# A change to a kernel

A Trainium2 kernel in Tile for eight cores. Each change is traced through the code before it is run; then its result is given, and at the end why.

## The inputs

From the reference program:

~~~python
D_MODEL = 1024
BATCH = 1
SEQ = 1024
DEPTH = 1
CHUNK = 64
D_MIX = D_MODEL
D_ATTN = D_MIX // 2
D_SSM = D_MIX - D_ATTN
HEAD_DIM = 64
N_Q_HEADS = D_ATTN // HEAD_DIM
N_KV_HEADS = 2
GQA_GROUP = N_Q_HEADS // N_KV_HEADS
D_KV = N_KV_HEADS * HEAD_DIM
WINDOW = 128
WINDOW_CHUNKS = WINDOW // CHUNK
SSM_GROUP_CH = 16
N_SSM_GROUPS = D_SSM // SSM_GROUP_CH
SSM_STATE = 64
D_IN_PROJ = D_ATTN + 2 * D_KV + D_SSM
D_FF = 2816
EPS = 1e-6
DT_MIN = 1e-3
DT_MAX = 1e-1
kernel_name = "hymba_swa_sink_s5_macaron"
~~~

The reference program's inputs, by name, type and shape, before any split over the cores:

~~~text
x: bfloat16 [1, 1024, 1024]
ff1_norm: bfloat16 [1, 1024]
ff1_w_gate: bfloat16 [1, 1024, 2816]
ff1_w_up: bfloat16 [1, 1024, 2816]
ff1_w_down: bfloat16 [1, 2816, 1024]
mix_norm: bfloat16 [1, 1024]
w_in: bfloat16 [1, 1024, 1280]
sink: bfloat16 [1, 8]
a_re: bfloat16 [1, 32, 64]
a_im: bfloat16 [1, 32, 64]
b_re: bfloat16 [1, 32, 64, 16]
b_im: bfloat16 [1, 32, 64, 16]
c_re: bfloat16 [1, 32, 16, 64]
c_im: bfloat16 [1, 32, 16, 64]
d_skip: bfloat16 [1, 512]
log_dt: bfloat16 [1, 32]
w_glu: bfloat16 [1, 512, 512]
b_glu: bfloat16 [1, 512]
attn_out_norm: bfloat16 [1, 512]
ssm_out_norm: bfloat16 [1, 512]
w_out: bfloat16 [1, 1024, 1024]
ff2_norm: bfloat16 [1, 1024]
ff2_w_gate: bfloat16 [1, 1024, 2816]
ff2_w_up: bfloat16 [1, 1024, 2816]
ff2_w_down: bfloat16 [1, 2816, 1024]
final_norm: bfloat16 [1024]
~~~

## The kernel

This version passes the check below. Parts that the changes do not touch are left out, as marked.

~~~python
import math
import numpy as np
import concourse.bass as bass
import concourse.tile as tile
from concourse import mybir
from concourse.kernels.custom_comms.operand import DstId, remote_transfer
from concourse.libnrt import (
    PhysicalAddress,
    TRN2_NUM_CORES_PER_NODE,
    get_dma_mask_from_physical,
    logical_to_physical_core_id,
)
F32 = mybir.dt.float32
BF16 = mybir.dt.bfloat16
ALU = mybir.AluOpType
ACT = mybir.ActivationFunctionType
AX = mybir.AxisListType
GROUPS = [list(range(8))]
EPS = 1e-6
D = 1024
KT = 8
NM = 11
DEPTH = 4
MAGIC = 12582912.0
TWO_PI = 6.2831845
NODE = TRN2_NUM_CORES_PER_NODE
SLOT_ALIKE = all(
# ... lines 28 to 67 left out
def input_shard_spec():
    g8 = ("core_a", "core_b", "hbm")
    return {
        "ff1_w_gate": (None, None, "hbm"),
        "ff1_w_up": (None, None, "hbm"),
        "ff1_w_down": (None, "hbm", None),
        "ff2_w_gate": (None, None, "hbm"),
        "ff2_w_up": (None, None, "hbm"),
# ... lines 76 to 85 left out
def kernel(tc, ins, outs):
# ... lines 87 to 89 left out
    from contextlib import ExitStack
    bf = ml_dtypes.bfloat16
    V, gp, sp, act = nc.vector, nc.gpsimd, nc.sync, nc.scalar
    ident_np = np.eye(128, dtype=np.float32)
    pe_ = np.arange(128)
    kc = np.arange(128)
    dist = np.abs((pe_ % 64)[:, None] - (kc[None, :] - 64)).astype(np.float32)
    slope = lambda c: 2.0 ** -(2 * c + pe_ // 64 + 1.0)
    bias_np = np.stack([-slope(c)[:, None] * dist for c in range(4)], 1).reshape(128, 512)
    pair_np = (pe_[:, None] % 64 == pe_[None, :] % 64).astype(np.float32)
    tau_np = np.tile(np.concatenate([np.arange(9), np.arange(7, -1, -1), np.arange(128)])[None].astype(np.float32), (128, 1))
    cst_np = np.concatenate([ident_np, bias_np, tau_np, pair_np], 1).astype(bf)
    flag_np = np.zeros((8, 1), np.float32)
    flag_np[0, 0] = -1e30
    c_cst = nc.inline_tensor(cst_np, name="c_cst")
    c_flag = nc.inline_tensor(flag_np, name="c_flag")
    with ExitStack() as es:
        wp = es.enter_context(tc.tile_pool(name="wp", bufs=1))
        cp = es.enter_context(tc.tile_pool(name="cp", bufs=1))
        wk = es.enter_context(tc.tile_pool(name="wk", bufs=1))
        sg_pool = es.enter_context(tc.tile_pool(name="sgp", bufs=2))
        PS = bass.MemoryType.PSUM
        pg_ = es.enter_context(tc.tile_pool(name="pg", bufs=2, space=PS))
        pd_ = es.enter_context(tc.tile_pool(name="pd", bufs=2, space=PS))
        pm_ = es.enter_context(tc.tile_pool(name="pm", bufs=4, space=PS))
        def mbank(shape, dt=F32, name="mb"):
            return pm_.tile(shape, dt, tag="m", name=name)
        def dbank():
            return pd_.tile([128, 512], F32, tag="d", name="db")
        def pt2(name, shape, dt=F32):
            return wk.tile(shape, dt, name=name)
        HF = [slice(0, 64), slice(64, 128)]
        OWN, PRT = HF
        mhalf = cp.tile([128, 1], F32, name="mhalf")
        V.memset(mhalf[:], -0.5)
        mone = cp.tile([128, 2], F32, name="mone")
        V.memset(mone[:], -1.0)
        wact = cp.tile([128, 1], F32, name="wact")
        junk = cp.tile([128, 512], BF16, name="junk")
        V.memset(junk[:], 0.0)
        def warm(n):
            ps = pg_.tile([128, 512], F32, tag="g", name="pw")
            for _ in range(n):
                nc.tensor.matmul(ps[:], junk[:, 0:128], junk[:], start=True, stop=True)
        def gain_bc(nm, src, ld, tag=None):
            t = cp.tile([128, D], BF16, name=nm, tag=tag or nm)
            ld(out=t[:], in_=src.partition_broadcast(128))
            return t
        def gain_half(nm, src, ld):
            t = cp.tile([128, 512], BF16, name=nm)
            for j in range(2):
                ld(out=t[HF[j], :], in_=src[j * 512:(j + 1) * 512].partition_broadcast(64))
            return t
        g1 = gain_bc("g1", ins["ff1_norm"][0], act.dma_start)
        cst = cp.tile([128, 913], BF16, name="cst")
        act.dma_start(out=cst[:], in_=c_cst[:])
        ident = cst[:, 0:128]
        TAU = cst[:, 640:785]
        pid_s = sp.partition_id()
        xin = [cp.tile([128, D], BF16, name="xin%d" % h) for h in range(2)]
        own_t = pid_s * 64
        prt_t = (pid_s // 2) * 128 + ((pid_s + 1) % 2) * 64
        def load_x(h):
            xh = ins["x"][0, 512 * h:512 * (h + 1), :]
            sp.dma_start(out=xin[h][OWN, :], in_=xh[bass.ds(own_t, 64), :])
            sp.dma_start(out=xin[h][PRT, :], in_=xh[bass.ds(prt_t, 64), :])
        xres = [cp.tile([128, 512], BF16, name="xres%d" % h) for h in range(2)]
        def load_xres(h):
            xh = ins["x"][0, 512 * h:512 * (h + 1), :]
            for j in range(2):
                sp.dma_start(out=xres[h][HF[j], :], in_=xh[bass.ds(own_t, 64), j * 512:(j + 1) * 512])
        stg = cp.tile([128, 83], BF16, name="stg")
        cl = cp.tile([32, 2, 128], BF16, name="cl")
        bglr = cp.tile([1, 512], BF16, name="bglr")
        flag = cp.tile([128, 1], F32, name="flag")
        def small_loads():
            gp.dma_start(out=stg[:, 2:4], in_=ins["a_im"][0].rearrange("(q g) p -> (g p) q", g=2))
            for g in range(2):
                gp.dma_start(out=stg[g * 64:(g + 1) * 64, 4:6], in_=ins["log_dt"][0].rearrange("(q g) -> g q", g=2)[g].partition_broadcast(64))
            gp.dma_start(out=stg[:, 0:2], in_=ins["a_re"][0].rearrange("(q g) p -> (g p) q", g=2))
            for k, nm in enumerate(("b_re", "b_im")):
                gp.dma_start(out=stg[:, 6 + 32 * k:38 + 32 * k].rearrange("p (q h) -> p q h", q=2), in_=ins[nm][0].rearrange("(q g) p h -> (g p) q h", g=2))
            yield
            for k, nm in enumerate(("c_re", "c_im")):
                for q in range(2):
                    gp.dma_start(out=cl[q * 16:(q + 1) * 16, k, :].rearrange("h (g p) -> h g p", g=2), in_=ins[nm][0, 2 * q:2 * q + 2].rearrange("g h p -> h g p"))
            for h in range(2):
                gp.dma_start(out=stg[h * 64:(h + 1) * 64, 70:71], in_=ins["d_skip"][0].rearrange("(c o) -> c o", o=1))
            gp.dma_start(out=stg[:, 71:75], in_=ins["attn_out_norm"][0].rearrange("(k p) -> p k", p=128))
            gp.dma_start(out=stg[:, 75:79], in_=ins["ssm_out_norm"][0].rearrange("(k p) -> p k", p=128))
            for e in range(2):
                gp.dma_start(out=stg[e * 64:(e + 1) * 64, 79:83], in_=ins["sink"][0].rearrange("(c e) -> e c", e=2)[e].partition_broadcast(64))
            gp.dma_start(out=bglr[:], in_=ins["b_glu"][:])
            pid_g = gp.partition_id()
            gp.dma_start(out=flag[:], in_=c_flag[bass.ds(pid_g, 1), :].partition_broadcast(128).rearrange("p a b -> p (a b)"))
            yield
        flight = []
        def paced(out, in_):
            i = sp.dma_start(out=out, in_=in_)
            if len(flight) >= DEPTH:
                tc.add_manual_dep(
                    i.ins, flight[-DEPTH].ins.name,
                    mybir.DependencyInfo(mybir.DependencyClass.Sync, mybir.DependencyReason.DATA),
                    reason="loads in flight")
            flight.append(i)
        def load_gu(wgd, wud):
            gs, us = [], []
            for i in range(6):
                w = 256 if i < 5 else 128
                g = wp.tile([128, KT, w], BF16, tag="ag%d" % i, name="wg%d" % i)
                u = wp.tile([128, KT, w], BF16, tag="au%d" % i, name="wu%d" % i)
                n = 2 if i < 5 else 1
                for t, d in ((g, wgd), (u, wud)):
                    v = d[0, :, i * 256:i * 256 + w].rearrange("(k p) f -> p k f", p=128)
                    for j in range(n):
                        ks = slice(j * KT // n, (j + 1) * KT // n)
                        paced(t[:, ks, :], v[:, ks, :])
                gs.append(g)
                us.append(u)
            return gs, us
        def load_d(wdd):
            ds_ = [wp.tile([128, 2 if i < 5 else 1, D], BF16, tag="ad%d" % i, name="wd%d" % i) for i in range(6)]
            for j in range(2):
                sl = slice(j * 512, (j + 1) * 512)
                for i in range(6):
                    n = 2 if i < 5 else 1
                    paced(ds_[i][:, :, sl], wdd[0, 2 * i * 128:(2 * i + n) * 128, sl].rearrange("(n p) d -> p n d", p=128))
            return ds_
        sl_ = small_loads()
        next(sl_)
        load_x(0)
        load_x(1)
        f1g, f1u = load_gu(ins["ff1_w_gate"], ins["ff1_w_up"])
        for h in range(2):
            load_xres(h)
        f1d = load_d(ins["ff1_w_down"])
        gmix = gain_half("gmix", ins["mix_norm"][0], paced)
        w_in = wp.tile([128, KT, 1280], BF16, name="w_in")
        w_out = wp.tile([128, KT, D], BF16, name="w_out")
        w_glu = wp.tile([128, 4, 512], BF16, name="w_glu")
        def load_k(t, src, lo, hi, step):
            v = src[0, :, lo:hi].rearrange("(k p) f -> p k f", p=128)
            for k in range(0, t.shape[1], step):
                paced(t[:, k:k + step, lo:hi], v[:, k:k + step, :])
        load_k(w_in, ins["w_in"], 768, 1280, 2)
        load_k(w_in, ins["w_in"], 512, 768, 4)
        load_k(w_in, ins["w_in"], 0, 512, 2)
        load_k(w_glu, ins["w_glu"], 0, 512, 2)
        load_k(w_out, ins["w_out"], 0, D, 1)
        def load_f2():
            g2 = gain_half("g2", ins["ff2_norm"][0], paced)
            f2g, f2u = load_gu(ins["ff2_w_gate"], ins["ff2_w_up"])
            f2d = load_d(ins["ff2_w_down"])
            gf = gain_half("gf", ins["final_norm"][:], paced)
            return g2, f2g, f2u, f2d, gf
        ones = cp.tile([128, 1], BF16, name="ones")
        V.memset(ones[:], 1.0 / 512)
        onesr = cp.tile([1, 64], BF16, name="onesr")
        V.memset(onesr[:], 1.0)
        def rstd_of(ss, rows, eps, name):
            e = wk.tile([128, 1], F32, name=name + "_e")
            r = wk.tile([128, 1], F32, name=name + "_r")
            if len(ss) == 2:
                V.scalar_tensor_tensor(e[rows], ss[0], eps, ss[1], ALU.add, ALU.add)
            else:
                V.tensor_scalar(e[rows], ss[0], eps, None, ALU.add)
            gp.tensor_tensor(r[rows], e[rows], mhalf[rows], ALU.pow)
            return r
        def norm_x():
            ss, xs, r = [], [], []
            for h in range(2):
                ss.append(wk.tile([128, 2], F32, name="x%d_ss" % h))
                xs.append(wk.tile([128, D], BF16, tag="xs%d" % h, name="x%d_xs" % h))
                V.scalar_tensor_tensor(xs[h][:, 0:512], xin[h][:, 0:512], 1.0 / D, xin[h][:, 0:512], ALU.mult, ALU.mult, accum_out=ss[h][:, 0:1])
                act.activation(xs[h][:, 512:1024], xin[h][:, 512:1024], ACT.Square, scale=1.0 / 32, accum_out=ss[h][:, 1:2])
                r.append(rstd_of([ss[h][:, 0:1], ss[h][:, 1:2]], slice(0, 128), EPS, "x%d" % h))
            for h in range(2):
                for i in range(2):
                    sl = slice(i * 512, (i + 1) * 512)
                    V.scalar_tensor_tensor(xs[h][:, sl], xin[h][:, sl], r[h][:], g1[:, sl], ALU.mult, ALU.mult)
            return xs
        pairs = cp.tile([128, 128], F32, name="pairs")
        def norm_sq(xt, h, name):
            ss = wk.tile([128, 1], F32, name=name + "_ss")
            ys = wk.tile([128, 512], BF16, tag="ys%d" % h, name=name + "_ys")
            act.activation(ys[:], xt[:], ACT.Square, scale=1.0 / 32, accum_out=ss[:])
            return ss, ys
        def norm_r(n, name):
            pss = mbank([128, 1])
            nc.tensor.matmul(pss[:], pairs[:], n[0][:], start=True, stop=True)
            return rstd_of([pss[:]], slice(0, 128), EPS, name)
        def norm_y(n, xt, r, gh):
            V.scalar_tensor_tensor(n[1][:], xt[:], r[:], gh[:], ALU.mult, ALU.mult)
            return n[1]
        def norm_own(xt, gh, h, name):
            n = norm_sq(xt, h, name)
            return norm_y(n, xt, norm_r(n, name), gh)
        def transpose_own(ys, dst):
            pt = mbank([128, 4, 128], BF16)
            for a in range(4):
                nc.tensor.transpose(pt[:, a, :], ys[:, a * 128:(a + 1) * 128], ident)
            pv = pt[:].rearrange("p a (b t) -> p a b t", b=2)
            act.copy(dst[:, 0:2], pv[:, 0:2])
            V.tensor_copy(dst[:, 2:4], pv[:, 2:4])
        def transpose_x(xs, dst, both):
            for i in range(2):
                pt = mbank([128, 4, 128], BF16)
                for k in range(4):
                    kt = i * 4 + k
                    nc.tensor.transpose(pt[:, k, :], xs[:, kt * 128:(kt + 1) * 128], ident)
                if i == 1 and both:
                    V.tensor_copy(dst[:, 4:8, :], pt[:])
                else:
                    act.copy(dst[:, 4 * i:4 * i + 4, :], pt[:])
        def gu(gs, us, xv, hT, i, bank=None):
            n = 2 if i < 5 else 1
            ps = mbank([128, 2, 2, 128]) if bank else pg_.tile([128, 2, 2, 128], F32, tag="g", name="ps")
            for b in range(n):
                for j, w in enumerate((gs, us)):
                    for kt in range(KT):
                        nc.tensor.matmul(ps[:, j, b, :], w[i][:, kt, b * 128:(b + 1) * 128], xv(kt), start=(kt == 0), stop=(kt == KT - 1))
            th = sg_pool.tile([128, 2, 128], F32, tag="th", name="th")
            act.activation(th[:, 0:n, :], ps[:, 0, 0:n, :], ACT.Tanh, scale=0.5)
            tm = sg_pool.tile([128, 2, 128], F32, tag="tm", name="tm")
            f2 = lambda ap: ap.rearrange("p b t -> p (b t)")
            V.scalar_tensor_tensor(f2(tm[:, 0:n, :]), f2(th[:, 0:n, :]), 1.0, f2(ps[:, 0, 0:n, :]), ALU.add, ALU.mult)
            V.tensor_tensor(hT[:, 2 * i:2 * i + n, :], tm[:, 0:n, :], ps[:, 1, 0:n, :], ALU.mult)
        X = [wk.tile([128, 512], F32, name="X%d" % h) for h in range(2)]
        T = [wk.tile([128, 512], F32, name="T%d" % h) for h in range(2)]
        def down_steps(ds_, hT, resid, h, snd):
            for j in range(2):
                sl = slice(j * 512, (j + 1) * 512)
                ps = dbank()
                for m in range(NM):
                    nc.tensor.matmul(ps[:], hT[:, m, :], ds_[m // 2][:, m % 2, sl], start=(m == 0), stop=(m == NM - 1))
                    if m == NM - 1:
                        act.copy(snd[PRT, sl], ps[PRT, :])
                    yield
                V.scalar_tensor_tensor(T[h][HF[j], :], ps[OWN, :], 0.25, resid[HF[j], :], ALU.mult, ALU.add)
                yield
        def take(gen, n):
            for _ in range(n):
                next(gen, None)
        def new_snd(h, name):
            return wk.tile([128, D], BF16, tag="xs%d" % h, name=name + "snd")
        def down(ds_, hT, resid, h, snd):
            for _ in down_steps(ds_, hT, resid, h, snd):
                pass
        def swap(snd, h):
            rcv = RCV[h]
            exch(tc, CX[0], [rcv[:]], lambda r: [(r ^ 1, snd[PRT, j * 512:(j + 1) * 512], rcv[HF[j], :], 8) for j in range(2)], 16)
        def join(h):
            V.scalar_tensor_tensor(X[h][:], RCV[h][:], 0.25, T[h][:], ALU.mult, ALU.add)
        def new_h2():
            return wk.tile([128, NM, 2, 128], BF16, tag="hT", name="hT2")
        khal = [wk.tile([128, 2, 64], BF16, name="khal%d" % h) for h in range(3)]
        vhal = [wk.tile([64, 128], BF16, name="vhal%d" % h) for h in range(3)]
        V.memset(khal[0][:], 0.0)
        V.memset(vhal[0][:], 0.0)
        RCV = [wk.tile([128, 512], BF16, name="rcv%d" % h) for h in range(2)]
        xTx = wk.tile([128, 2 * D], BF16, name="xTx")
        XTB = [xTx[:, h * D:(h + 1) * D] for h in range(2)]
        CX = [None]
        def settle():
            c, _, sends = CX[0]
            for k, n, srcs in sends:
                c.wait_inc(c.sems[k], n, acquire_for_writing=srcs, block_collective=True)
        P = {}
        stf = wk.tile([128, 83], F32, name="stf")
        are, aim, ldt = stf[:, 0:2], stf[:, 2:4], stf[:, 4:6]
        def prep_a():
# ... lines 361 to 366 left out
            def frac(en, dst, src, shape, name):
                r = pt2(name + "_r", shape)
                en.tensor_scalar(r[:], src, MAGIC, MAGIC, ALU.add, ALU.subtract)
                en.tensor_tensor(dst, src, r[:], ALU.subtract)
# ... lines 371 to 380 left out
            NA = 17
            ang = wk.tile([128, 2, 2, 145], F32, tag="pr_", name="ang")
# ... lines 383 to 403 left out
            CO = tri[:, 1, :, NA:145]
            SI = tri[:, 0, :, NA:145]
# ... lines 406 to 409 left out
        VB = pt2("VB", [128, 2, 2, 4, 2, 64], BF16)
        CL = pt2("CL", [128, 2, 2, 9, 64], BF16)
        Kw = pt2("Kw", [128, 7, 2, 64], BF16)
        rsc = pt2("rsc", [128, 2, 2, 64])
        def prep_b():
# ... lines 415 to 439 left out
            def cmul(en, a_r, a_i, b_r, b_i, shape, name):
                ts = [wk.tile(shape, F32, tag="cm%s%d" % ("v" if en is V else "p", i), name=name + "t%d" % i) for i in range(4)]
# ... lines 442 to 458 left out
            def make_CL(en, q):
# ... lines 460 to 466 left out
                for g in range(2):
                    rs = slice(g * 64, (g + 1) * 64)
                    cs = slice((2 * q + g) * 16, (2 * q + g + 1) * 16)
                    for p_, ia, ib in ((0, 0, 1), (1, 2, 3)):
                        en.tensor_tensor(CL[rs, q, p_, 0, cs], ts[ia][rs, 0, :], ts[ib][rs, 0, :], ALU.subtract)
                        cv = CL[rs, q, p_, 1:9, cs].rearrange("p (ii ih) h -> p ih ii h", ih=2)
                        ca = ts[ia][rs, 1:9, :].rearrange("p (ih ii) h -> p ih ii h", ih=2)
                        cb = ts[ib][rs, 1:9, :].rearrange("p (ih ii) h -> p ih ii h", ih=2)
                        en.tensor_tensor(cv, ca, cb, ALU.subtract)
                    yield
# ... lines 477 to 479 left out
            for q in range(2):
# ... lines 481 to 483 left out
                bib = Bi[:, q, :].unsqueeze(1).broadcast_to([128, 8, 16])
                ts = cmul(V, lrb, lib, brb, bib, [128, 8, 16], "vb%d" % q)
                yield
                for g in range(2):
                    rs = slice(g * 64, (g + 1) * 64)
                    cs = slice((2 * q + g) * 16, (2 * q + g + 1) * 16)
                    tv = [t[rs].rearrange("p (jh jj) h -> p jj jh h", jh=2) for t in ts]
                    V.tensor_tensor(VB[rs, q, 0, :, :, cs], tv[0], tv[1], ALU.subtract)
                    V.tensor_tensor(VB[rs, q, 1, :, :, cs], tv[2], tv[3], ALU.add)
                yield
            BD = pt2("BD", [128, 2, 2, 2, 64], BF16)
            for k in range(2):
                V.tensor_copy(BD[:, :, :, k, :], VB[:, :, :, 3, 1, :])
            for _ in make_CL(V, 1):
                yield
            gp.tensor_copy(stf[:, 70:83], stg[:, 70:83])
            biast = [pt2("biast0", [128, 4, 128], BF16), cst[:, 128:640].rearrange("p (c k) -> p c k", c=4)]
            gp.tensor_scalar(biast[0][:, :, 0:64], biast[1][:, :, 0:64], flag[:], None, ALU.add)
            gp.tensor_copy(biast[0][:, :, 64:128], biast[1][:, :, 64:128])
            Vw = pt2("Vw", [128, 2, 2, 4, 128], BF16)
            P.update(Vw=Vw, Kw=Kw, CL=CL, bias=biast)
            yield "K"
            pk = mbank([128, 8, 64])
            n = 0
            for q in range(2):
                for pr in range(2):
                    nc.tensor.matmul(pk[:].rearrange("p t h -> p (t h)"), BD[:, q, pr].rearrange("p j c -> p (j c)"),
                                     CL[:, q, pr, 0:8, :].rearrange("p t h -> p (t h)"), start=(n == 0), stop=(n == 3))
                    n += 1
# ... lines 513 to 517 left out
            V.tensor_copy(Kw[64:128, 4:7, 1, :], pk[64:128, 1:7:2, :])
            V.scalar_tensor_tensor(Kw[0:64, 3, 0, :], ident[0:64, 0:64], dsk[0:64], pk[0:64, 0, :], ALU.mult, ALU.add)
            V.scalar_tensor_tensor(Kw[64:128, 3, 1, :], ident[64:128, 64:128], dsk[64:128], pk[64:128, 0, :], ALU.mult, ALU.add)
            yield
            pvs = []
            for q in range(2):
                pv = mbank([128, 2, 4, 128], BF16)
                for pr in range(2):
                    for jj in range(4):
                        nc.tensor.transpose(pv[:, pr, jj, :], VB[:, q, pr, jj].rearrange("p a c -> p (a c)"), ident)
                pvs.append(pv)
            yield
            act.copy(Vw[:, 0], pvs[0][:])
            yield
            act.copy(Vw[:, 1], pvs[1][:])
        Ss, Zs = [], []
        for h in range(2):
            Ss.append(wk.tile([128, 2, 2, 65], BF16, name="S%d" % h))
            Zs.append(wk.tile([128, 2, 2, 64], F32, name="Z%d" % h))
        V.memset(Ss[0][:, :, :, 0:1], 0.0)
        def t_(name, h, shape, dt=BF16, rows=None):
            one = name in ("rA", "rB", "rR", "pr_", "pn", "pTs", "aT", "asq", "sT", "sF", "ssq", "thg")
            return wk.tile(shape, dt, name="%s%d" % (name, h), tag=name if one else "%s%d" % (name, h))
        M = [{"urcv": wk.tile([128, 8, 32], BF16, name="urcv%d" % h), "zb": wk.tile([128, 4, 64], BF16, name="zb%d" % h)} for h in range(2)]
        def m_n1(h):
            M[h]["n"] = norm_sq(X[h], h, "nm%d" % h)
        def m_n2(h):
            M[h]["r"] = norm_r(M[h]["n"], "nm%d" % h)
        def m_n3(h):
            M[h]["ys"] = norm_y(M[h]["n"], X[h], M[h]["r"], gmix)
        def m_t(h):
            W = M[h]
            xTm4 = t_("xTm", h, [128, 4, 2, 64])
            transpose_own(W["ys"], xTm4)
            W["xTm"] = lambda kt: xTm4[:, kt % 4, kt // 4, :]
        def m_u(h):
            W = M[h]
            xTm = W["xTm"]
            pu = mbank([128, 4, 64])
            for c in range(4):
                for kt in range(KT):
                    nc.tensor.matmul(pu[:, c, :], w_in[:, kt, 768 + c * 128:768 + (c + 1) * 128], xTm(kt), start=(kt == 0), stop=(kt == KT - 1))
            ub = t_("ub", h, [128, 4, 2, 32])
            for jh in range(2):
                i_ap = pu[:].rearrange("p c (k jh jj) -> p c k jh jj", jh=2, jj=4)[:, :, :, jh, :]
                o_ap = ub[:, :, jh, :].rearrange("p c (k jj) -> p c k jj", jj=4)
                if jh == 0:
                    act.copy(o_ap, i_ap)
                else:
                    V.tensor_copy(o_ap, i_ap)
            W["ub"] = ub
        def s_u(h):
            ub = M[h]["ub"]
            urcv = M[h]["urcv"]
            exch(
                tc, CX[0], [urcv[:]],
                lambda r: [
                    (d, ub[d % 2 * 64:d % 2 * 64 + 64, d // 2, jh, :], urcv[jh * 64:jh * 64 + 64, r, :], 1)
                    for d in range(8) for jh in range(2)
                ], 16)
        def m_kv(h):
            W = M[h]
            xTm = W["xTm"]
            pkv = mbank([128, 2, 128])
            for kt in range(KT):
                nc.tensor.matmul(pkv[:, 0, 0:64], w_in[:, kt, 512:640], xTm(kt), start=(kt == 0), stop=(kt == KT - 1))
            for kt in range(KT):
                nc.tensor.matmul(pkv[64:128, 1, :], xTm(kt), w_in[:, kt, 640:768], start=(kt == 0), stop=(kt == KT - 1))
            kown = t_("kown", h, [128, 2, 64])
            vt = t_("vt", h, [128, 128])
            act.copy(kown[:, 0, :], pkv[:, 0, 0:64])
            V.tensor_copy(kown[0:64, 1, :], pkv[64:128, 0, 0:64])
            V.tensor_copy(kown[64:128, 1, :], pkv[0:64, 0, 0:64])
            act.copy(vt[64:128, :], pkv[64:128, 1, :])
            W.update(kown=kown, vt=vt)
        def s_kv(h):
            kown, vt = M[h]["kown"], M[h]["vt"]
            def halo(r):
                to = h if r < 7 else h + 1
                d = (r + 1) % 8
                return [(d, kown[:], khal[to][:], 4), (d, vt[64:128, :], vhal[to][:], 4)]
            if h == 0:
                exch(tc, CX[0], [khal[0][:], vhal[0][:], khal[1][:], vhal[1][:]], halo, 8)
            else:
                exch(tc, CX[0], [khal[1][:], vhal[1][:], khal[2][:], vhal[2][:]], halo, 8)
        def m_q(h):
            W = M[h]
            xTm = W["xTm"]
            pq = mbank([128, 4, 64])
            for c in range(4):
                for kt in range(KT):
                    nc.tensor.matmul(pq[:, c, :], w_in[:, kt, c * 128:(c + 1) * 128], xTm(kt), start=(kt == 0), stop=(kt == KT - 1))
            qT = t_("qT", h, [128, 4, 64])
            act.mul(qT[:], pq[:], 0.125)
            W["qT"] = qT
        def m_ssm(h):
            W = M[h]
            urcv = W["urcv"]
            U = urcv[:].rearrange("p r (k jj) -> p (r k) jj", jj=4)
            Vw, Kw, CL = P["Vw"], P["Kw"], P["CL"]
            tb = [128, 2, 2, 64]
            COb = P["CO"][:, :, h * 64:(h + 1) * 64].unsqueeze(1).broadcast_to(tb)
            SIb = P["SI"][:, :, h * 64:(h + 1) * 64].unsqueeze(1).broadcast_to(tb)
            pv = mbank(tb)
            W["U"] = U
            for pr in range(2):
                for q in range(2):
                    for jj in range(4):
                        nc.tensor.matmul(pv[:, pr, q, :], Vw[:, q, pr, jj, :], U[:, :, jj], start=(jj == 0), stop=(jj == 3))
            A, B, R = t_("rA", h, tb, F32), t_("rB", h, tb, F32), t_("rR", h, tb, F32)
            V.tensor_tensor(A[:], pv[:], COb, ALU.mult)
            V.tensor_tensor(B[:], pv[:], SIb, ALU.mult)
            V.tensor_tensor(R[:, 0], A[:, 0], B[:, 1], ALU.add)
            V.tensor_tensor(R[:, 1], A[:, 1], B[:, 0], ALU.subtract)
            W.update(A=A, B=B, R=R, COb=COb, SIb=SIb)
        def m_scan(h):
            W = M[h]
            A, B, R, COb, SIb = (W[k] for k in ("A", "B", "R", "COb", "SIb"))
            S, Z = Ss[h], Zs[h]
            if h == 1:
                car = wk.tile([128, 2, 2], F32, name="car")
                V.tensor_tensor(car[:], Zs[0][:, :, :, 63], P["r8"].unsqueeze(1).broadcast_to([128, 2, 2]), ALU.mult)
                V.tensor_tensor(R[:, :, :, 0], R[:, :, :, 0], car[:], ALU.add)
                V.tensor_copy(S[:, :, :, 0:1], Ss[0][:, :, :, 64:65])
            fl = lambda ap: ap.rearrange("p a q k -> p (a q k)")
            V.tensor_tensor_scan(fl(Z[:]), fl(P["rsc"][:]), fl(R[:]), 0.0, ALU.mult, ALU.add)
            V.tensor_tensor(A[:], Z[:], COb, ALU.mult)
            V.tensor_tensor(B[:], Z[:], SIb, ALU.mult)
            V.tensor_tensor(S[:, 0, :, 1:65], A[:, 0], B[:, 1], ALU.subtract)
            V.tensor_tensor(S[:, 1, :, 1:65], B[:, 0], A[:, 1], ALU.add)
        def m_conv(h):
            U, Kw = M[h]["U"], P["Kw"]
            py = mbank([128, 64, 4])
            M[h]["py"] = py
            for dd in (0, 1, 2, 3, -1, -2, -3):
                j0, j1 = max(0, -dd), min(4, 4 - dd)
                nc.tensor.matmul(py[:, :, j0 + dd:j1 + dd], Kw[:, dd + 3].rearrange("p a h -> p (a h)"), U[:, :, j0:j1], start=(dd == 0), stop=False)
        def m_y(h):
            W, CL, S = M[h], P["CL"], Ss[h]
            py = W["py"]
            n = 0
            for q in range(2):
                for pr in range(2):
                    for ii in range(4):
                        n += 1
                        lh = CL[:, q, pr, 1 + 2 * ii:3 + 2 * ii, :].rearrange("p a h -> p (a h)")
                        nc.tensor.matmul(py[:, :, ii], lh, S[:, pr, q, 0:64], start=False, stop=(n == 16))
            zs = t_("zs", h, [64, 64, 2, 4])
            for ih in range(2):
                act.activation(zs[:, :, ih, :], py[ih * 64:(ih + 1) * 64], ACT.Gelu_apprx_tanh)
            W["zs"] = zs
        def s_z(h):
            zf = M[h]["zs"][:].rearrange("p k a b -> p (k a b)")
            zb = M[h]["zb"]
            exch(
                tc, CX[0], [zb[:]],
                lambda r: [
                    (d, zf[:, d * 64:(d + 1) * 64], zb[r % 2 * 64:r % 2 * 64 + 64, r // 2, :], 2) for d in range(8)
                ], 16)
        def m_attn(h):
            W = M[h]
            kown, vt, qT = W["kown"], W["vt"], W["qT"]
            V.tensor_copy(vt[0:64, :], vhal[h][:])
            sc = mbank([128, 4, 128])
            nc.tensor.matmul(sc[:], ident, P["bias"][h][:, :, :], start=True, stop=False)
            for src, off in ((kown, 64), (khal[h], 0)):
                for c in range(4):
                    for e in range(2):
                        rw = slice(e * 64, (e + 1) * 64)
                        nc.tensor.matmul(sc[rw, c, off:off + 64], qT[rw, c, :], src[rw, 0 if e == c // 2 else 1, :], start=False, stop=(off == 0 and c == 3))
            nmx = t_("nmx", h, [128, 4], F32)
            V.tensor_reduce(nmx[:], sc[:], AX.X, ALU.max)
            mx = t_("mx", h, [128, 4], F32)
            V.tensor_tensor(mx[:], nmx[:], P["sink"], ALU.max)
            ngm = t_("ngm", h, [128, 4], F32)
            V.tensor_scalar(ngm[:], mx[:], -1.0, None, ALU.mult)
            esk = t_("esk", h, [128, 4], F32)
            V.tensor_tensor(esk[:], P["sink"], mx[:], ALU.subtract)
            pr_ = t_("pr_", h, [128, 4, 128], F32)
            dsum = t_("dsum", h, [128, 4], F32)
            act.activation(esk[:], esk[:], ACT.Exp)
            for c in range(4):
                act.activation(pr_[:, c, :], sc[:, c, :], ACT.Exp, bias=ngm[:, c:c + 1], accum_out=dsum[:, c:c + 1])
            W.update(pr_=pr_, dsum=dsum, esk=esk)
        def m_attn_b(h):
            W = M[h]
            pr_, dsum, esk, vt = W["pr_"], W["dsum"], W["esk"], W["vt"]
            V.tensor_tensor(dsum[:], dsum[:], esk[:], ALU.add)
            V.reciprocal(dsum[:], dsum[:])
            pn = t_("pn", h, [128, 4, 128])
            V.tensor_tensor(pn[:], pr_[:], dsum[:].unsqueeze(2).broadcast_to([128, 4, 128]), ALU.mult)
            pT = mbank([128, 4, 128], BF16)
            for c in range(4):
                nc.tensor.transpose(pT[:, c, :], pn[:, c, :], ident)
            pTs = t_("pTs", h, [128, 4, 128])
            act.copy(pTs[:], pT[:])
            W["pTs"] = pTs
        def m_attn_c(h):
            W = M[h]
            pTs, vt = W["pTs"], W["vt"]
            po = mbank([128, 4, 64])
            for kv in range(2):
                for e in range(2):
                    nc.tensor.matmul(po[e * 64:(e + 1) * 64, 2 * kv:2 * kv + 2, :], vt[:, kv * 64:(kv + 1) * 64], pTs[:, 2 * kv:2 * kv + 2, e * 64:(e + 1) * 64], start=True, stop=True)
            asq = t_("asq", h, [128, 4, 64])
            act.activation(asq[:], po[:], ACT.Square)
            aT = t_("aT", h, [128, 4, 64])
            V.tensor_tensor(aT[:], po[:], P["ga"].unsqueeze(2).broadcast_to([128, 4, 64]), ALU.mult)
            W.update(aT=aT, asq=asq)
        if True:
# ... lines 728 to 733 left out
            def branch_mm(src, w0):
# ... lines 735 to 738 left out
                return ps
            def branch_add(ps, r, base, dst):
                V.scalar_tensor_tensor(dst[:], ps[:], r[:], base[:], ALU.mult, ALU.add)
        def m_ao_r(h):
            M[h]["ra"] = branch_r(M[h]["asq"], EPS, "ra%d" % h)
        def m_ao_mm(h):
            M[h]["pa"] = branch_mm(M[h]["aT"], 0)
        def m_ao_add(h):
            branch_add(M[h]["pa"], M[h]["ra"], X[h], T[h])
        def m_glu(h):
            W = M[h]
            zb = W["zb"]
            pgl = mbank([128, 4, 64])
            for nt in range(4):
                nc.tensor.matmul(pgl[:, nt, :], bglr[:, nt * 128:(nt + 1) * 128], onesr[:], start=True, stop=False)
                for m in range(4):
                    nc.tensor.matmul(pgl[:, nt, :], w_glu[:, m, nt * 128:(nt + 1) * 128], zb[:, m, :], start=False, stop=(m == 3))
            W["pgl"] = pgl
        def m_glu_t(h):
            W = M[h]
            pgl, zb = W["pgl"], W["zb"]
            th = t_("thg", h, [128, 4, 64], F32)
            act.activation(th[:], pgl[:], ACT.Tanh, scale=0.5)
            sF = t_("sF", h, [128, 4, 64], F32)
            fl3 = lambda ap: ap.rearrange("p a b -> p (a b)")
            V.scalar_tensor_tensor(fl3(sF[:]), fl3(th[:]), 1.0, fl3(zb[:]), ALU.add, ALU.mult)
            ssq = t_("ssq", h, [128, 4, 64])
            act.activation(ssq[:], sF[:], ACT.Square)
            sT = t_("sT", h, [128, 4, 64])
            V.tensor_tensor(sT[:], sF[:], P["gs"].unsqueeze(2).broadcast_to([128, 4, 64]), ALU.mult)
            W.update(sT=sT, ssq=ssq)
        def m_go_r(h):
            M[h]["rs"] = branch_r(M[h]["ssq"], 4 * EPS, "rs%d" % h)
        def m_go(h):
            branch_add(branch_mm(M[h]["sT"], 4), M[h]["rs"], T[h], X[h])
        def m_x2a(h):
            M[h]["n"] = norm_sq(X[h], h, "n2%d" % h)
        def m_x2b(h):
            M[h]["r"] = norm_r(M[h]["n"], "n2%d" % h)
        def m_x2c(h):
            M[h]["y2"] = norm_y(M[h]["n"], X[h], M[h]["r"], g2)
        def m_x2(h):
            xT2 = XTB[h].rearrange("p (s a b t) -> p s a b t", s=2, a=4, b=2)
            transpose_own(M[h]["y2"], xT2[:, 0])
            M[h]["xT2"] = xT2
        def s_x2(h):
            xT2 = M[h]["xT2"]
            exch(tc, CX[0], [xT2[:, 1]], lambda r: [(r ^ 1, xT2[:, 0], xT2[:, 1], 16)], 16)
        allo = [None]
        def final(h):
            M[h]["yo"] = norm_own(X[h], gf, h, "nf%d" % h)
        def s_final(h):
            al, yo = allo[0], M[h]["yo"]
            exch(tc, CX[0], [al[:, h]], lambda r: [(0, yo[:], al[:, h, r, :], 8)],
                 lambda r: 64 if r == 0 else 0)
        def store(h):
            with tc.If(pid_s == 0):
                for j in range(2):
                    ov = out[0, 512 * h:512 * (h + 1), j * 512:(j + 1) * 512].rearrange("(r t) d -> t r d", t=64)
                    sp.dma_start(out=ov, in_=allo[0][HF[j], h])
        ET = mybir.EngineType
        pb = prep_b()
        ca = ExitStack()
        recv_a = [t[:] for t in khal + vhal] + XTB + [RCV[h][:] for h in range(2)] + [M[h][n][:] for h in range(2) for n in ("urcv", "zb")]
# ... lines 803 to 806 left out
        pa = prep_a()
        act.activation(wact[:], mhalf[:], ACT.Exp)
        warm(22)
        xs = norm_x()
        xTv = xTx[:].rearrange("p (k h t) -> p k h t", k=KT, h=2)
        transpose_x(xs[0], xTv[:, :, 0, :], False)
        warm(2)
        transpose_x(xs[1], xTv[:, :, 1, :], True)
        next(pa)
        hT = new_h2()
        v0, v1 = [lambda kt, h=h: xTv[:, kt, h, :] for h in range(2)]
        hA, hB = hT[:, :, 0, :], hT[:, :, 1, :]
        def gA(i):
            gu(f1g, f1u, v0, hA, i, True)
        def gB(i):
            gu(f1g, f1u, v1, hB, i, True)
        gA(0)
        next(pa)
        next(pa)
        next(sl_)
        gp.tensor_copy(pairs[:], cst[:, 785:913])
        gB(0)
        for _ in pa:
            pass
        gA(1)
        gB(1)
        next(pb)
        gA(2)
        gA(3)
        next(pb)
        gB(2)
        next(pb)
        gA(4)
        next(pb)
        gA(5)
        next(pb)
        gB(3)
        next(pb)
        gB(5)
        sA = new_snd(0, "f10")
        dA = down_steps(f1d, hA, xres[0], 0, sA)
        next(pb)
        take(dA, 12)
        next(pb)
        take(dA, 12)
        assert next(pb) == "K"
        g2, f2g, f2u, f2d, gf = load_f2()
        xa, xb = [XTB[h].rearrange("p (s a b t) -> p s a b t", s=2, a=4, b=2) for h in range(2)]
        va = lambda kt: xa[:, :, kt % 4, kt // 4, :]
        vb = lambda kt: xb[:, :, kt % 4, kt // 4, :]
        swap(sA, 0)
        sB = new_snd(1, "f11")
        dn = down_steps(f1d, hB, xres[1], 1, sB)
        gB(4)
        next(pb)
        take(dn, 6)
        join(0)
        m_n1(0)
        next(pb)
        m_n2(0)
        next(pb)
        next(pb)
        m_n3(0)
        next(pb)
        take(dn, 3)
        m_t(0)
        next(pb, None)
        take(dn, 1)
        m_u(0)
        s_u(0)
        m_kv(0)
        s_kv(0)
        m_q(0)
        take(dn, 13)
        swap(sB, 1)
        m_ssm(0)
        m_conv(0)
        m_attn(0)
        m_scan(0)
        take(dn, 1)
        warm(4)
        m_y(0)
        s_z(0)
        warm(3)
        m_attn_b(0)
        warm(2)
        join(1)
        m_n1(1)
        m_attn_c(0)
        warm(1)
        m_n2(1)
        m_ao_r(0)
        m_ao_mm(0)
        m_n3(1)
        m_ao_add(0)
        m_t(1)
        m_glu(0)
        m_glu_t(0)
        m_u(1)
        m_go_r(0)
        m_go(0)
        s_u(1)
        m_x2a(0)
        m_kv(1)
        s_kv(1)
        m_q(1)
        m_x2b(0)
        m_ssm(1)
        m_x2c(0)
        warm(3)
        m_x2(0)
        s_x2(0)
        h2 = wk.tile([128, 2, NM, 128], BF16, tag="hT", name="h2")
        h2a, h2b = h2[:, 0], h2[:, 1]
        m_conv(1)
        m_scan(1)
        warm(3)
        m_y(1)
        s_z(1)
        m_attn(1)
        gu(f2g, f2u, va, h2a, 0)
        m_attn_b(1)
        m_attn_c(1)
        m_ao_r(1)
        m_glu(1)
        m_glu_t(1)
        m_ao_mm(1)
        m_ao_add(1)
        gu(f2g, f2u, va, h2a, 1)
        m_go_r(1)
        m_go(1)
        m_x2a(1)
        gu(f2g, f2u, va, h2a, 2)
        m_x2b(1)
        m_x2c(1)
        gu(f2g, f2u, va, h2a, 3)
        m_x2(1)
        s_x2(1)
        settle()
        ca.close()
        allo[0] = wp.tile([128, 2, 8, 512], BF16, tag="w_in", name="allo")
        recv_b = [allo[0][:]] + [RCV[h][:] for h in range(2)]
        CX[0] = [es.enter_context(tc.collective(replica_groups=GROUPS, shared_outs=recv_b, sems=8, stream="b")), 0, []]
        gu(f2g, f2u, va, h2a, 4)
        gu(f2g, f2u, va, h2a, 5)
        s2a = new_snd(0, "f20")
        down(f2d, h2a, X[0], 0, s2a)
        swap(s2a, 0)
        for i in range(3):
            gu(f2g, f2u, vb, h2b, i)
        join(0)
        final(0)
        s_final(0)
        s2b = new_snd(1, "f21")
        for i in range(3, 6):
            gu(f2g, f2u, vb, h2b, i)
        down(f2d, h2b, X[1], 1, s2b)
        store(0)
        swap(s2b, 1)
        join(1)
        final(1)
        s_final(1)
        store(1)
        settle()
~~~

## The check

Each version is built for the chip and then run in the instruction-level simulator with its race detector on. The run must end, and the outputs must be finite and agree with the reference within bounds. A version can fail by a data race, a semaphore race, a deadlock, NaN or inf, wrong values, a read of memory that it has not written, or a refusal by the build. The simulator fills memory that was never written with NaN and refuses most reads of bytes that still belong to an earlier tile. Tile gives a tile its slot at its first write; tiles of one tag take their slots in the order in which the code first writes them, while other ready work may be reordered; a deadlock over slots is found when the kernel is built.

## Change 1, to the kernel above

~~~diff
--- before.py
+++ after.py
@@ -98,9 +98,10 @@
     bias_np = np.stack([-slope(c)[:, None] * dist for c in range(4)], 1).reshape(128, 512)
     pair_np = (pe_[:, None] % 64 == pe_[None, :] % 64).astype(np.float32)
     tau_np = np.tile(np.concatenate([np.arange(9), np.arange(7, -1, -1), np.arange(128)])[None].astype(np.float32), (128, 1))
-    cst_np = np.concatenate([ident_np, bias_np, tau_np, pair_np], 1).astype(bf)
+    cst_np = np.concatenate([ident_np, tau_np, pair_np], 1).astype(bf)
     flag_np = np.zeros((8, 1), np.float32)
     flag_np[0, 0] = -1e30
+    c_bias = nc.inline_tensor(bias_np.astype(bf), name="c_bias")
     c_cst = nc.inline_tensor(cst_np, name="c_cst")
     c_flag = nc.inline_tensor(flag_np, name="c_flag")
     with ExitStack() as es:
@@ -122,6 +123,8 @@
         OWN, PRT = HF
         mhalf = cp.tile([128, 1], F32, name="mhalf")
         V.memset(mhalf[:], -0.5)
+        epst = cp.tile([128, 1], F32, name="epst")
+        V.memset(epst[:], EPS)
         mone = cp.tile([128, 2], F32, name="mone")
         V.memset(mone[:], -1.0)
         wact = cp.tile([128, 1], F32, name="wact")
@@ -141,10 +144,11 @@
                 ld(out=t[HF[j], :], in_=src[j * 512:(j + 1) * 512].partition_broadcast(64))
             return t
         g1 = gain_bc("g1", ins["ff1_norm"][0], act.dma_start)
-        cst = cp.tile([128, 913], BF16, name="cst")
+        cst = cp.tile([128, 401], BF16, name="cst")
+        cbias = cp.tile([128, 512], BF16, name="cbias")
         act.dma_start(out=cst[:], in_=c_cst[:])
         ident = cst[:, 0:128]
-        TAU = cst[:, 640:785]
+        TAU = cst[:, 128:273]
         pid_s = sp.partition_id()
         xin = [cp.tile([128, D], BF16, name="xin%d" % h) for h in range(2)]
         own_t = pid_s * 64
@@ -194,18 +198,16 @@
             flight.append(i)
         def load_gu(wgd, wud):
             gs, us = [], []
-            for i in range(6):
-                w = 256 if i < 5 else 128
-                g = wp.tile([128, KT, w], BF16, tag="ag%d" % i, name="wg%d" % i)
-                u = wp.tile([128, KT, w], BF16, tag="au%d" % i, name="wu%d" % i)
-                n = 2 if i < 5 else 1
-                for t, d in ((g, wgd), (u, wud)):
+            for i in range(5):
+                w, cuts = (256, (0, 4, 8)) if i < 4 else (384, (0, 3, 6, 8))
+                for nm, d, ts in (("g", wgd, gs), ("u", wud, us)):
+                    t = wp.tile([128, KT, w], BF16, tag="a%s%d" % (nm, i), name="w%s%d" % (nm, i))
                     v = d[0, :, i * 256:i * 256 + w].rearrange("(k p) f -> p k f", p=128)
-                    for j in range(n):
-                        ks = slice(j * KT // n, (j + 1) * KT // n)
-                        paced(t[:, ks, :], v[:, ks, :])
-                gs.append(g)
-                us.append(u)
+                    for a, b in zip(cuts, cuts[1:]):
+                        paced(t[:, a:b, :], v[:, a:b, :])
+                    ts.append(lambda kt, b, t=t: t[:, kt, b * 128:(b + 1) * 128])
+            for ts in (gs, us):
+                ts.append(lambda kt, b, f=ts[4]: f(kt, b + 2))
             return gs, us
         def load_d(wdd):
             ds_ = [wp.tile([128, 2 if i < 5 else 1, D], BF16, tag="ad%d" % i, name="wd%d" % i) for i in range(6)]
@@ -220,9 +222,10 @@
         load_x(0)
         load_x(1)
         f1g, f1u = load_gu(ins["ff1_w_gate"], ins["ff1_w_up"])
+        f1d = load_d(ins["ff1_w_down"])
         for h in range(2):
             load_xres(h)
-        f1d = load_d(ins["ff1_w_down"])
+        sp.dma_start(out=cbias[:], in_=c_bias[:])
         gmix = gain_half("gmix", ins["mix_norm"][0], paced)
         w_in = wp.tile([128, KT, 1280], BF16, name="w_in")
         w_out = wp.tile([128, KT, D], BF16, name="w_out")
@@ -278,6 +281,14 @@
             pss = mbank([128, 1])
             nc.tensor.matmul(pss[:], pairs[:], n[0][:], start=True, stop=True)
             return rstd_of([pss[:]], slice(0, 128), EPS, name)
+        def norm_r_sqrt(n, name):
+            pss = mbank([128, 1])
+            nc.tensor.matmul(pss[:], pairs[:], n[0][:], start=True, stop=True)
+            e = wk.tile([128, 1], F32, name=name + "_e")
+            r = wk.tile([128, 1], F32, name=name + "_r")
+            act.activation(e[:], pss[:], ACT.Sqrt, bias=epst[:])
+            V.reciprocal(r[:], e[:])
+            return r
         def norm_y(n, xt, r, gh):
             V.scalar_tensor_tensor(n[1][:], xt[:], r[:], gh[:], ALU.mult, ALU.mult)
             return n[1]
@@ -307,13 +318,15 @@
             for b in range(n):
                 for j, w in enumerate((gs, us)):
                     for kt in range(KT):
-                        nc.tensor.matmul(ps[:, j, b, :], w[i][:, kt, b * 128:(b + 1) * 128], xv(kt), start=(kt == 0), stop=(kt == KT - 1))
-            th = sg_pool.tile([128, 2, 128], F32, tag="th", name="th")
-            act.activation(th[:, 0:n, :], ps[:, 0, 0:n, :], ACT.Tanh, scale=0.5)
-            tm = sg_pool.tile([128, 2, 128], F32, tag="tm", name="tm")
-            f2 = lambda ap: ap.rearrange("p b t -> p (b t)")
-            V.scalar_tensor_tensor(f2(tm[:, 0:n, :]), f2(th[:, 0:n, :]), 1.0, f2(ps[:, 0, 0:n, :]), ALU.add, ALU.mult)
-            V.tensor_tensor(hT[:, 2 * i:2 * i + n, :], tm[:, 0:n, :], ps[:, 1, 0:n, :], ALU.mult)
+                        nc.tensor.matmul(ps[:, j, b, :], w[i](kt, b), xv(kt), start=(kt == 0), stop=(kt == KT - 1))
+            def rest():
+                th = sg_pool.tile([128, 2, 128], F32, tag="th", name="th")
+                act.activation(th[:, 0:n, :], ps[:, 0, 0:n, :], ACT.Tanh, scale=0.5)
+                tm = sg_pool.tile([128, 2, 128], F32, tag="tm", name="tm")
+                f2 = lambda ap: ap.rearrange("p b t -> p (b t)")
+                V.scalar_tensor_tensor(f2(tm[:, 0:n, :]), f2(th[:, 0:n, :]), 1.0, f2(ps[:, 0, 0:n, :]), ALU.add, ALU.mult)
+                V.tensor_tensor(hT[:, 2 * i:2 * i + n, :], tm[:, 0:n, :], ps[:, 1, 0:n, :], ALU.mult)
+            return rest
         X = [wk.tile([128, 512], F32, name="X%d" % h) for h in range(2)]
         T = [wk.tile([128, 512], F32, name="T%d" % h) for h in range(2)]
         def down_steps(ds_, hT, resid, h, snd):
@@ -323,7 +336,11 @@
                 for m in range(NM):
                     nc.tensor.matmul(ps[:], hT[:, m, :], ds_[m // 2][:, m % 2, sl], start=(m == 0), stop=(m == NM - 1))
                     if m == NM - 1:
-                        act.copy(snd[PRT, sl], ps[PRT, :])
+                        a = slice(j * 512, j * 512 + 256)
+                        b = slice(j * 512 + 256, (j + 1) * 512)
+                        act.copy(snd[PRT, a if j else sl], ps[PRT, 0:256 if j else 512])
+                        if j:
+                            V.tensor_copy(snd[PRT, b], ps[PRT, 256:512])
                     yield
                 V.scalar_tensor_tensor(T[h][HF[j], :], ps[OWN, :], 0.25, resid[HF[j], :], ALU.mult, ALU.add)
                 yield
@@ -497,12 +514,12 @@
             for _ in make_CL(V, 1):
                 yield
             gp.tensor_copy(stf[:, 70:83], stg[:, 70:83])
-            biast = [pt2("biast0", [128, 4, 128], BF16), cst[:, 128:640].rearrange("p (c k) -> p c k", c=4)]
-            gp.tensor_scalar(biast[0][:, :, 0:64], biast[1][:, :, 0:64], flag[:], None, ALU.add)
-            gp.tensor_copy(biast[0][:, :, 64:128], biast[1][:, :, 64:128])
+            biast = [pt2("biast0", [128, 4, 128], BF16), cbias[:].rearrange("p (c k) -> p c k", c=4)]
             Vw = pt2("Vw", [128, 2, 2, 4, 128], BF16)
             P.update(Vw=Vw, Kw=Kw, CL=CL, bias=biast)
             yield "K"
+            gp.tensor_scalar(biast[0][:, :, 0:64], biast[1][:, :, 0:64], flag[:], None, ALU.add)
+            gp.tensor_copy(biast[0][:, :, 64:128], biast[1][:, :, 64:128])
             pk = mbank([128, 8, 64])
             n = 0
             for q in range(2):
@@ -785,8 +802,12 @@
             xT2 = M[h]["xT2"]
             exch(tc, CX[0], [xT2[:, 1]], lambda r: [(r ^ 1, xT2[:, 0], xT2[:, 1], 16)], 16)
         allo = [None]
-        def final(h):
-            M[h]["yo"] = norm_own(X[h], gf, h, "nf%d" % h)
+        def fin_a(h):
+            M[h]["n"] = norm_sq(X[h], h, "nf%d" % h)
+        def fin_b(h, sqrt=False):
+            M[h]["r"] = (norm_r_sqrt if sqrt else norm_r)(M[h]["n"], "nf%d" % h)
+        def fin_c(h):
+            M[h]["yo"] = norm_y(M[h]["n"], X[h], M[h]["r"], gf)
         def s_final(h):
             al, yo = allo[0], M[h]["yo"]
             exch(tc, CX[0], [al[:, h]], lambda r: [(0, yo[:], al[:, h, r, :], 8)],
@@ -817,32 +838,31 @@
         v0, v1 = [lambda kt, h=h: xTv[:, kt, h, :] for h in range(2)]
         hA, hB = hT[:, :, 0, :], hT[:, :, 1, :]
         def gA(i):
-            gu(f1g, f1u, v0, hA, i, True)
+            gu(f1g, f1u, v0, hA, i, True)()
         def gB(i):
-            gu(f1g, f1u, v1, hB, i, True)
+            return gu(f1g, f1u, v1, hB, i, True)
         gA(0)
         next(pa)
         next(pa)
         next(sl_)
-        gp.tensor_copy(pairs[:], cst[:, 785:913])
-        gB(0)
+        gp.tensor_copy(pairs[:], cst[:, 273:401])
+        gB(0)()
         for _ in pa:
             pass
         gA(1)
-        gB(1)
+        gB(1)()
         next(pb)
         gA(2)
         gA(3)
         next(pb)
-        gB(2)
+        gB(2)()
         next(pb)
         gA(4)
         next(pb)
         gA(5)
         next(pb)
-        gB(3)
-        next(pb)
-        gB(5)
+        gB(5)()
+        next(pb)
         sA = new_snd(0, "f10")
         dA = down_steps(f1d, hA, xres[0], 0, sA)
         next(pb)
@@ -857,89 +877,90 @@
         swap(sA, 0)
         sB = new_snd(1, "f11")
         dn = down_steps(f1d, hB, xres[1], 1, sB)
-        gB(4)
-        next(pb)
-        take(dn, 6)
+        gB(3)()
+        next(pb)
         join(0)
         m_n1(0)
         next(pb)
+        next(pb)
+        next(pb)
         m_n2(0)
         next(pb)
-        next(pb)
+        r4 = gB(4)
         m_n3(0)
-        next(pb)
-        take(dn, 3)
+        next(pb, None)
         m_t(0)
-        next(pb, None)
-        take(dn, 1)
+        r4()
+        take(dn, 2)
         m_u(0)
         s_u(0)
         m_kv(0)
         s_kv(0)
         m_q(0)
-        take(dn, 13)
-        swap(sB, 1)
+        take(dn, 6)
         m_ssm(0)
         m_conv(0)
         m_attn(0)
         m_scan(0)
-        take(dn, 1)
-        warm(4)
+        take(dn, 9)
         m_y(0)
         s_z(0)
-        warm(3)
         m_attn_b(0)
-        warm(2)
+        take(dn, 7)
+        swap(sB, 1)
+        m_attn_c(0)
+        m_ao_r(0)
+        m_ao_mm(0)
+        m_ao_add(0)
+        m_glu(0)
+        m_glu_t(0)
+        m_go_r(0)
         join(1)
         m_n1(1)
-        m_attn_c(0)
-        warm(1)
+        m_go(0)
         m_n2(1)
-        m_ao_r(0)
-        m_ao_mm(0)
+        m_x2a(0)
         m_n3(1)
-        m_ao_add(0)
+        m_x2b(0)
         m_t(1)
-        m_glu(0)
-        m_glu_t(0)
+        m_x2c(0)
         m_u(1)
-        m_go_r(0)
-        m_go(0)
         s_u(1)
-        m_x2a(0)
-        m_kv(1)
-        s_kv(1)
-        m_q(1)
-        m_x2b(0)
-        m_ssm(1)
-        m_x2c(0)
-        warm(3)
         m_x2(0)
         s_x2(0)
         h2 = wk.tile([128, 2, NM, 128], BF16, tag="hT", name="h2")
         h2a, h2b = h2[:, 0], h2[:, 1]
+        def fA(i):
+            gu(f2g, f2u, va, h2a, i)()
+        def fB(i):
+            gu(f2g, f2u, vb, h2b, i)()
+        m_kv(1)
+        s_kv(1)
+        m_q(1)
+        m_ssm(1)
+        m_scan(1)
         m_conv(1)
-        m_scan(1)
-        warm(3)
+        fA(0)
         m_y(1)
         s_z(1)
         m_attn(1)
-        gu(f2g, f2u, va, h2a, 0)
+        fA(1)
         m_attn_b(1)
+        fA(2)
         m_attn_c(1)
         m_ao_r(1)
         m_glu(1)
         m_glu_t(1)
         m_ao_mm(1)
         m_ao_add(1)
-        gu(f2g, f2u, va, h2a, 1)
+        fA(3)
         m_go_r(1)
         m_go(1)
         m_x2a(1)
-        gu(f2g, f2u, va, h2a, 2)
+        fA(4)
         m_x2b(1)
         m_x2c(1)
-        gu(f2g, f2u, va, h2a, 3)
+        fA(5)
         m_x2(1)
         s_x2(1)
         settle()
@@ -947,24 +968,29 @@
         allo[0] = wp.tile([128, 2, 8, 512], BF16, tag="w_in", name="allo")
         recv_b = [allo[0][:]] + [RCV[h][:] for h in range(2)]
         CX[0] = [es.enter_context(tc.collective(replica_groups=GROUPS, shared_outs=recv_b, sems=8, stream="b")), 0, []]
-        gu(f2g, f2u, va, h2a, 4)
-        gu(f2g, f2u, va, h2a, 5)
         s2a = new_snd(0, "f20")
         down(f2d, h2a, X[0], 0, s2a)
         swap(s2a, 0)
-        for i in range(3):
-            gu(f2g, f2u, vb, h2b, i)
+        fB(0)
+        fB(1)
         join(0)
-        final(0)
+        fin_a(0)
+        fB(2)
+        fin_b(0)
+        fB(3)
+        fin_c(0)
         s_final(0)
         s2b = new_snd(1, "f21")
-        for i in range(3, 6):
-            gu(f2g, f2u, vb, h2b, i)
+        fB(4)
+        fB(5)
+        act.activation(wact[:], epst[:], ACT.Sqrt)
         down(f2d, h2b, X[1], 1, s2b)
         store(0)
         swap(s2b, 1)
         join(1)
-        final(1)
+        fin_a(1)
+        fin_b(1, True)
+        fin_c(1)
         s_final(1)
         store(1)
         settle()
~~~

### Trace

1. The diff, hunk by hunk.
 - Constants: the bias leaves `cst_np` for `c_bias`. `cst` shrinks to 401 columns, `cbias` [128,512] is new, and `TAU` becomes 128:273.
 - `epst` [128,1] F32 is added, memset to EPS.
 - `load_gu`: five tiles instead of six, the last 384 wide, tags `ag0..4`/`au0..4`; closures replace tiles.
 - Loads: `f1d` before `xres`, then the `cbias` load on SP.
 - `norm_r_sqrt` is added.
 - `gu` returns `rest`, which does the tanh and products later.
 - `down_steps`: the j=1 evacuation is split between ScalarE and VectorE.
 - `prep_b`: the `biast[0]` writes move after `yield "K"`.
 - `final` becomes `fin_a/b/c`.
 - Main sequence: `gB(3)`, `gB(4)`, `dn`, swaps, `m_x2(0)`, `fA` and `fB` are reordered; most `warm` calls go.

2. Constant columns: ident 0:128, tau 9+8+128=145 at 128:273, pair 128 at 273:401, 401 in all. `pairs` is copied from `cst[:, 273:401]`, which matches. The bf16 start 546 bytes is a multiple of 2, as the Trainium skill's SBUF page requires for a 2-byte dtype. The visible users of the old bias columns now use `cbias`. The left-out parts of `prep_a`, `prep_b` and `branch_r` are not guessed at.

3. Who writes `cbias` before it is read? `sp.dma_start(out=cbias[:], in_=c_bias[:])` is traced before `w_in`, and the GpSimd reads come after "K", so Tile records the dependency. `biast[0]` is written in the first segment after "K"; its reader `m_attn(0)` is traced much later. Columns 0:64 and 64:128 together cover all 128. `P.update` only stores the handle.

4. Gate/up tiles. For i=0..3 the columns are i*256 to i*256+256. For i=4 they are 1024:1408, cut on k at 0,3,6,8, so every k row is loaded. Entry 5 is `f(kt, b + 2)`, with b=0 giving local columns 256:384, global 1280:1408, the old tile 5. `t=t` and `f=ts[4]` bind at definition, so there is no late-binding fault. Bytes per partition per matrix: before 5*4096+2048=22528, now 4*4096+6144=22528. `cst` plus `cbias` is 802+1024 against 1826. Growth is essentially `epst`; the full total cannot be formed.

5. Slot order for weights. `load_f2()` is traced before `gB(3)` and `gB(4)`. Does the second `wg3` or `wg4` block for ever? The new tile's first write waits for the release of the first tile, which includes these later readers. `gB(3)` needs only first-half weights, `xTx` and a bank. `gB(4)` needs the same; its bank may follow `pss`, which needs `join(0)` and hence `swap(sA)`. Nothing in that chain reads second-half weights: `swap(sA)` sends `sA`, finished by `dA`. A fixed SP queue with the swap behind the load would be a concern, but the issuing engine of `exch` is left out. No printed dependency closes a cycle.

6. `prep_b` trips. Before "K": after `gB(1)`, `gA(3)`, `gB(2)`, `gA(4)`, `gA(5)`, `gB(5)`, after `dA` is made, and between its two takes: 8, then the assert is the ninth, as before. After "K": one after `gB(3)`, three after `m_n1`, one after `m_n2`, making five plain calls, then `next(pb, None)`. The old sequence also had five plus one. The three printed yields do not make five, so the left-out lines must hold the others; the count is preserved, hence no new StopIteration, and `Vw` is finished before `m_ssm(0)`.

7. Banks of tag "m", four slots. Taking the segments in order, around this place the first writes are `gB(3)`, `pk`, `pv0`, `pv1`, `pss`, `gB(4)`, `m_t`, `m_u`. The fifth, `pss`, needs `gB(3)`'s `rest`, run at once. The sixth, `gB(4)`, can take the slot of `pk`, read by the `Kw` lines before the transposes are traced. `m_t` can take the slot of `pv0`, copied before or beside it. `m_u` can take that of `pv1`, copied by `next(pb, None)`. `r4()` releases the `gB(4)` bank before `m_u` and reads nothing from a later tile. Later, `py` is held over `sc` only, with two slots still free. No slot cycle.

8. `dn` trips: 12 yields per j, 24 in all. Takes are 2, 6, 9, 7: running totals 2, 8, 17, 24. Step 11 copies half 0, step 12 writes T for j=0, step 23 copies half 1, step 24 writes T for j=1. `swap(sB, 1)` and `join(1)` follow 24. The first take follows `r4()`, so is every `hB` slice written? gB(0),1,2,5,3,4 give m=0..3, 4..5, 10, 6..7, 8..9: all eleven. The m=8 matmul falls at step 9, well behind `r4()`. `dn` accumulates in "d" banks, so interleaved "m" matmuls leave its accumulation bits alone.

9. Split evacuation at j=1: ScalarE reads `ps[PRT, 0:256]` and VectorE `ps[PRT, 256:512]`, the same bank and quadrants. The Trainium skill's PSUM page makes concurrent reads by two engines a collision. Both name the same PSUM tile, and Tile serializes same-bank accesses by two engines within a tensor, so the pair is ordered. Destinations 512:768 and 768:1024 fill the half, both sources of the swap. Neighbouring `T[h]` work is also on VectorE and also tracked.

10. Exchanges in the first stream: swap0, u0, kv0, z0, swap1, u1, x2_0, kv1, z1, x2_1: ten as before, on every rank in the same order. `exch` is left out, so its semaphore numbering is not judged. Can a peer's `s_x2(0)` overwrite `xTx` while `gB(4)` reads it? The peer needs `zb` from every core, including this core's `s_z(0)`, which follows `m_y(0)`. In the traced order `gB(4)`'s matmuls stand before `m_y(0)`, and the Trainium skill says matmuls start and complete in program order. That orders the read first if the scheduler keeps the order; the ready signalling is not visible.

11. Second half. `fA(4)` and `fA(5)` now run before `ca.close()`, reading `xa` after `s_x2(0)`, as `fA(0..3)` did. `h2` first writes after all `dn` matmuls released `hT`. `m_x2c(0)` uses `M[0]["n"]` from `m_x2a(0)`, set before; h=1 has its own dictionary. Shared tags `rA`, `aT`, `sF`, `sT` are finished for h=0 before their h=1 first writes.

12. Square root: ScalarE may read PSUM, `epst` is a written [128,1] pointer, and VectorE's reciprocal takes SBUF. 1/sqrt(ss+EPS) equals the earlier power of -0.5, and `pairs` yields the sum of both partner rows. The table load is placed before each activation that needs one by the compiler, per the ScalarE page. The argument is at least 1e-6, so no inf. Sqrt's measured 58 ULP is far below bf16 rounding. `wact` is only a target.

13. Weighing: no certain fault is found. The riskiest access is the two-engine read of one bank in `down_steps`, closed by `V.tensor_copy(snd[PRT, b], ps[PRT, 256:512])` naming the same tracked tile `ps`. Next is the later `gB(4)` behind `load_f2`, for which no printed cycle exists; the residue is the unseen `exch`. The forecast is a pass.

Verdict before the run: it passes the check (chance of passing: 85 in 100).

### Result

The version passed the check.

## Why change 1 passed

A near version read memory that it had not written, or went out of bounds:

~~~text
concourse.bass_interp.WorkerFailure: Worker process crashed during simulation: 1 (exit code 1), 2 (exit code 1), 3 (exit code 1), 4 (exit code 1), 5 (exit code 1), 6 (exit code 1), 8 (exit code 1)
Worker 1 raised RuntimeError: Attempt to read data for sbuf tensor Vw_882 (id: 150) accessed memory that's uninitialized
(The other workers' errors are in this exception's `raised`, and on stderr.)
~~~

From that version to this one:

~~~diff
--- before.py
+++ after.py
@@ -884,4 +884,5 @@
         next(pb)
         next(pb)
+        next(pb)
         m_n2(0)
         next(pb)
~~~

The place most easily broken was the count of `next(pb)` calls. `prep_b` issues nothing unless resumed, and `act.copy(Vw[:, 1], pvs[1][:])` stands after its last printed `yield`. After `assert next(pb) == "K"` the old sequence resumed it five times and then called `next(pb, None)`. The new one does the same: one call after `gB(3)()`, three between `m_n1(0)` and `m_n2(0)`, one after `m_n2(0)`, then `next(pb, None)`.

The near version has two calls where this one has three, so five resumes in all. It ended with "sbuf tensor Vw_882 ... uninitialized". That fits a generator left at the yield in front of the last copy: `Vw[:, 0]` was written, `Vw[:, 1]` never issued, and `m_ssm(0)` reads `Vw[:, q, pr, jj, :]` for both q. The message names the tensor but not its half or its reader; these are likely. Three yields are printed after "K", so two are likely in the left-out lines.

`next(pb, None)` raises no error either way. The deciding rule comes from the code: an instruction behind an unreached yield does not exist, and Tile can order nothing against it. The message confirms the unwritten read.

The trace in hindsight. Step 6 decided it: eight resumes before the assert, five plain calls after it plus `next(pb, None)`, hence `Vw` complete before `m_ssm(0)`. The recount agrees. 

Step 6 inferred the hidden yields by equality with the old count; the near run supports that, since one resume fewer leaves `Vw` unwritten. Step 13 ranked the bank read in `down_steps` and `load_f2` above this count, although a missing resume would have been silent in the build. The pass settles, at the build, the slot order of steps 5 and 7. Steps 5, 10 and 13 left the unseen `exch` open; the pass shows no fault there in the simulator. No chip run is shown.

To carry over. When a change moves `next` calls on a generator that issues instructions, count the resumes against its yields up to the first reader of what its last segment writes; a final `next(pb, None)` hides a shortfall.
